# A change to a kernel

A Trainium2 kernel in raw Bass. Each change is traced through the code before it is run; then its result is given, and at the end why.

## The inputs

From the reference program:

~~~python
D_MODEL = 1024
BATCH = 1
SEQ = 512
DEPTH = 2
CTX_LEN = 256
GRID_W = 64
BLOCK = 128
WINDOW = 128
ROPE_BASE = 10000.0
EPS = 1e-6
NEG_INF = -1e30
H_A = 8
HKV_A = 2
G_A = H_A // HKV_A
HD_A = 64
SCALE_A = HD_A ** -0.5
H_B = 8
Q_LORA = 384
KV_LORA = 256
NOPE_B = 64
ROPE_B = 32
V_B = 64
SCALE_B = (NOPE_B + ROPE_B) ** -0.5
W_C = 512
CONV_K = 3
W_BRANCH = 512
IN_SIZES = (H_A * HD_A, HKV_A * HD_A, HKV_A * HD_A, W_BRANCH,
            Q_LORA, KV_LORA, ROPE_B, W_BRANCH,
            W_C, W_C, W_C, W_BRANCH,
            D_MODEL, D_MODEL, D_MODEL)
D_IN = sum(IN_SIZES)
HEAD_DIM = 64
Q_BLOCK = 128
NEG_BIG = -1e30
F_MIN = 1e-6
A_HEADS = 6
A_KV_HEADS = 2
ROPE_THETA = 10000.0
B_HEADS = 4
B_KEY_DIM = 64
B_CHUNK = 64
C_HEADS = 6
C_KV_HEADS = 2
C_BRANCHES = ((128, 1), (512, 4), (2048, 16))
D_FF = 2816
CONV_W = 3
A_W = A_HEADS * HEAD_DIM
B_W = B_HEADS * HEAD_DIM
B_K = B_HEADS * B_KEY_DIM
C_W = C_HEADS * HEAD_DIM
MIX_W = A_W + B_W + C_W
IN_W = sum(SPLITS)
def setup_inputs(seed=0):
    out = dict(first_inputs(seed))
    for name, value in second_inputs(seed + 1).items():
        if name != "x":
            out[name + "_2"] = value
    return out
def setup_inputs(seed=0):
    import zlib
    import numpy as np
    out = dict(_drawn_inputs(seed))
    spreads = {}
    factors = {'sink': 8.0,
     'g_qa': 8.0,
     'g_kva': 8.0,
     'b_ada_2': 2.681,
     'norm_g_2': 4.975,
     'a_q_norm_2': 8.0,
     'a_k_norm_2': 8.0,
     'b_out_norm_2': 8.0,
     'c_q_norm_2': 8.0,
     'c_k_norm_2': 8.0,
     'conv_b_2': 7.842}
    for name, (base, spread) in spreads.items():
        noise = np.random.default_rng([zlib.crc32(name.encode()), seed]).standard_normal(out[name].shape)
        drawn = base * np.exp(spread * noise) if base else spread * noise
        out[name] = jnp.asarray(drawn.astype(out[name].dtype))
    for name, factor in factors.items():
        out[name] = (out[name] * factor).astype(out[name].dtype)
    return out
~~~

## The kernel

This version passes the check below. Parts that the changes do not touch are left out, as marked.

~~~python
import numpy as np
import concourse.bass as bass
from concourse import mybir
from contextlib import ExitStack
F32 = mybir.dt.float32
F32R = mybir.dt.float32r
I32 = mybir.dt.int32
ALU = mybir.AluOpType
ACT = mybir.ActivationFunctionType
AX = mybir.AxisListType
P = 128
DM = 1024
KD = DM // P
SEQ = 512
CTX = 256
NT = SEQ + CTX
NXB = SEQ // P
NTB = NT // P
DEPTH = 2
# ... lines 20 to 27 left out
IN2 = dict(aq=0, ak=384, av=512, bq=640, bff=896, bfb=1152, bi=1408, bg=1664,
# ... lines 29 to 31 left out
HEADS_2 = 6
# ... lines 33 to 39 stand in the diff
    def add(name, key, source, start, n):
        rows.append((name, key, source, start, n))
# ... lines 42 to 61 left out
    batches, used = [], P + 1
    column = {}
    for name, key, source, start, n in rows:
# ... lines 65 to 71 left out
VECTOR_BATCHES, COLUMN = vector_rows()
VCOLS = P * len(VECTOR_BATCHES)
# ... lines 74 to 79 left out
    ident = np.eye(P, dtype=np.float32)
    ones = np.ones((P, P), np.float32)
# ... lines 82 to 90 left out
    rows = SEQ // 64
    def joint(rot_dim):
        row, col, inv = rope_tables(None, rot_dim // 2, rows)
# ... lines 94 to 101 left out
    after = np.where(k <= q, 0.0, NEG).astype(np.float32)
    one = np.concatenate([ident, ones, blocks, rotation(P, 64), rotation(P, 32), prev, after,
                          np.cos(ang_a), np.sin(ang_a), np.cos(ang_b), np.sin(ang_b)], 1)
    row, col, inv = rope_tables(None, 32, rows)
# ... lines 106 to 109 left out
    count = np.zeros(d.shape, np.float64)
# ... lines 111 to 123 left out
CHUNK = 1024
# ... lines 125 to 129 left out
MERGE_ROWS = (rows_of(*[("mod1", 0, c) for c in range(FIRST_CHUNKS, MOD1_CHUNKS)], *[("mod1", 1, c) for c in range(MOD1_CHUNKS)]),
# ... lines 131 to 135 left out
        self.known, self.events, self.count = known, {}, {}
    def up(self, sem, key=None):
        n = self.count[sem.name] = self.count.get(sem.name, 0) + 1
        if key is not None:
            assert (sem.name, key) not in self.events, (sem.name, key)
            self.events[sem.name, key] = n
        return sem, 1
    def at(self, sem, key):
        if sem.name.startswith("evacuated"):
            return self.events["use", key]
        return self.known[sem.name, key] if self.known else 1
    def slot(self, key):
        return self.events["slot", key]
def program(nc, D, out, known, stop=None):
    led = Ledger(known)
    up, at = led.up, led.at
    ctx = ExitStack()
    with ctx:
        BASE = 16544
        ctx.enter_context(nc.sbuf_tensor("arena", [P, int(ARENA_KB * 256)], F32))
        def place(name, shape, kb, dt=F32):
            return nc.alloc_sbuf_tensor_at(name, shape, dt, offset=BASE + int(kb * 1024))
        XT = place("XT", [P, KD, NT], 0)
        R0 = 24
# ... lines 160 to 168 left out
        RAWK = WK + 60
        NRAW, NWS = 3, 2
        RAW = [place(f"RAW{i}", [P, 1024], RAWK + 4 * i) for i in range(NRAW)]
        WH = [place(f"WH{i}", [P, 1024], RAWK + 12 + 4 * i, F32R) for i in range(NWS)]
        WL = [place(f"WL{i}", [P, 1024], RAWK + 20 + 4 * i, F32R) for i in range(NWS)]
        GV = [place(f"GV{i}", [P, NT], RAWK + 28 + 3 * i) for i in range(2)]
        CK = RAWK + 34
        VEC = place("VEC", [P, VCOLS], CK)
        CK += VCOLS * 4 / 1024
        CONST = place("CONST", [P, 7 * P], CK)
# ... lines 179 to 181 left out
        ident, ones, blockones, rot_a, rot_32, mask_prev, mask_next = (CONST[:, i * P:(i + 1) * P] for i in range(7))
# ... lines 183 to 186 left out
        MOD2 = [place(f"MOD2{i}", [P, 48], CK + .1875 * i) for i in range(2)]; CK += .375
        MOD1 = [MOD1, MOD1b]
        SCG = place("SCG", [P, KD, 2], CK); CK += .0625
        SC = place("SC", [P, 24], CK); CK += .125
        CS = place("CS", [P, 24], CK); CK += .125
        GG = place("GG", [P, KD, 2], CK); CK += .0625
        LB = place("LB", [P, 32], CK); CK += .125
        SMALL = place("SMALL", [P, 64], CK); CK += .25
        epsb = place("epsb", [P, 8], CK); CK += .0625
        NMAX = place("NMAX", [P, 48], CK); CK += .1875
        RSUM = place("RSUM", [P, 48], CK); CK += .1875
# ... lines 198 to 203 stand in the diff
        YL = place("YL", [P, 4, NT], WK + 12, F32R)
# ... lines 205 to 221 left out
        QA = place("QA", [P, 4, NT], MA + 33)
        KA = place("KA", [P, NT], MA + 45)
# ... lines 224 to 246 left out
        VROWS = place("VROWS", [P, len(VECTOR_BATCHES) * P], MA + 77)
# ... lines 248 to 251 left out
        HH2 = place("HH2", [P, KD, SEQ], R0, F32R)
        HL2 = place("HL2", [P, KD, SEQ], R0 + 16, F32R)
# ... lines 254 to 260 left out
        SQ2 = [place(f"SQ2{i}", [P, SEQ], R0 + 124 + 2 * i) for i in range(2)]
        ACC2 = place("ACC2", [P, SEQ], R0 + 128)
        RSTD2 = place("RSTD2", [P, SEQ], R0 + 130)
        QN2 = dict(a=place("QNA", [P, 4, SEQ], B0), c=place("QNC", [P, 4, SEQ], B0 + 8))
        VN2 = dict(a=place("VNA", [P, NXB, P], R0 + 60), c=place("VNC", [P, NXB, P], R0 + 62))
        YU2 = place("YU2", [P, 3, SEQ], B0 + 16)
        P2 = [[place(f"P2{i}{h}", [P, SEQ], B0 + 22 + 4 * i + 2 * h) for h in range(2)] for i in range(2)]
# ... lines 268 to 273 stand in the diff
        KK = place("KK", [P, 4, SEQ], B0 + 24)
        QH = place("QH", [P, 2, SEQ], B0 + 32)
        VH = place("VH", [P, NXB, 256], B0 + 36)
# ... lines 277 to 295 left out
        psum = [ctx.enter_context(nc.psum_tensor(f"ps{g}", [P, 1024], F32)) for g in range(4)]
        def sem(name):
            return ctx.enter_context(nc.semaphore(name))
        product_ready = sem("product_ready")
        evacuated = [sem(f"evacuated{g}") for g in range(4)]
        loaded = [sem(f"loaded{i}") for i in range(NRAW)]
        w_high = sem("w_high")
        w_low = sem("w_low")
        split_value = sem("split_value")
        split_high = sem("split_high")
        split_low = sem("split_low")
        norm_low = sem("norm_low")
        act_step = sem("act_step")
        dve_step = sem("dve_step")
        pool_step = sem("pool_step")
        const_in = sem("const_in")
        x_in = [sem(f"x_in{tb}") for tb in range(NTB)]
        rope_in = sem("rope_in")
        vec_in = sem("vec_in")
        vec0_in = sem("vec0_in")
        mod_in = [sem(f"mod_in{i}") for i in range(4 * FIRST_CHUNKS)]
        out_done = sem("out_done")
        const2_in = sem("const2_in")
        masks_in = sem("masks_in")
        mod_summed = sem("mod_summed")
        bias_in = sem("bias_in")
        to_act = sem("to_act")
        to_pe = sem("to_pe")
        to_pool = sem("to_pool")
        act_out = sem("act_out")
        probs_ready = sem("probs_ready")
        pool_out = sem("pool_out")
        units = []
# ... lines 329 to 344 left out
        def vec(name, key, i=0):
            c = COLUMN[name, key] + i
            return VEC[:, c:c + 1]
# ... lines 348 to 382 left out
        def vectors_of(chunk):
            return (0, 1) if chunk[0] == "mod1" else (2,)
# ... lines 385 to 401 left out
        def sum_tile(chunk, v):
            if (chunk, 0) in FEED_ROWS + ATTENTION_ROWS:
                n = (FEED_ROWS + ATTENTION_ROWS).index((chunk, 0)) // KD % 2
                return XT[:, 4 * n:4 * n + 4, SEQ:NT]
            slot = v if chunk[0] == "mod1" else chunk[2] % 2
            return MSUM[slot][:, :].rearrange("p (a b) -> p a b", a=4)
# ... lines 408 to 411 left out
        FIRST_UNITS = [("bff", 0), ("bfb", 0), ("bff", 1), ("bfb", 1), ("bg", 0), ("bg", 1), ("bq", 0)]
# ... lines 413 to 419 left out
            return ((0, 1), (2,), (3,), (0,), (1,), (2, 3))[s % SPAN]
# ... lines 421 to 426 stand in the diff
# ... lines 427 to 445 left out
        def _(pe):
# ... lines 447 to 449 left out
            def open_group(key, g=None):
                if g is None:
                    if group[0] % 4 == held[0]:
                        group[0] += 1
                    g = group[0] % 4
                    group[0] += 1
                led.events["slot", key] = g
                if uses[g]:
                    pe.wait_ge(evacuated[g], uses[g])
                uses[g] += 1
                led.events["use", key] = uses[g]
                return psum[g]
# ... lines 462 to 468 left out
            def given_back(key):
                led.events["unit_used", key] = led.count[product_ready.name]
            def channels(ps, unit, kt, c0, width, H, L, T, k0=0, first=True, last=True, stride=P, new=None,
                         midway=None):
                wh, wl = unit
                for k in range(kt):
                    if midway is not None and k == kt // 2:
                        midway()
                    if new is not None:
                        pe.wait_ge(low_done(new(k0 + k)), at(low_done(new(k0 + k)), new(k0 + k)))
                    w = [x[:, k * stride + c0:k * stride + c0 + width] for x in (wh, wl)]
                    for i, (a, b) in enumerate(((w[0], H), (w[0], L), (w[1], H))):
                        for t0, tn in segs(T):
                            ins = nc.tensor.matmul(ps[0:width, t0:t0 + tn], a, b[:, k0 + k, t0:t0 + tn],
                                                   start=first and k == 0 and i == 0,
                                                   stop=last and k == kt - 1 and i == 2)
                return ins
# ... lines 486 to 495 left out
            def gemm1(l, name, j, col, T, new=None, pieces=None, piece=64):
# ... lines 497 to 499 left out
                channels(ps, unit, KD, 0, P, HH, HL, T, new=new).then_inc(*up(product_ready, (l, name, j)))
                given_back((l, name, j))
            def modulation_units(rows):
                for chunk, k in rows:
                    name, l, c = chunk
                    source = "w_mod" if name == "mod1" else "w_ada_2"
                    key = chunk + (k,)
                    led.events["unit", key] = len(units)
                    units.append((key, [(source, l * DM + k * P, 1, c * CHUNK, CHUNK, CHUNK)], False))
# ... lines 509 to 522 stand in the diff
                for t0, tn in segs(T):
                    ins = nc.tensor.matmul(ps[:, t0:t0 + tn], mat, acc[:, t0:t0 + tn], start=True, stop=True)
                ins.then_inc(*up(product_ready, key))
            def sum_squares(key, n, sq, T):
                ps = open_group(key)
                for i in range(n):
                    pe.wait_ge(act_out, at(act_out, (key, "sq", i)))
# ... lines 530 to 533 left out
            def column_sums(ps, x, weight, T, first, last):
                for tb in range(T // P):
                    ins = nc.tensor.matmul(ps[:, tb:tb + 1], x[:, tb * P:(tb + 1) * P], weight[:, 0:1],
                                           start=first and tb == 0, stop=last and tb == T // P - 1)
                return ins
# ... lines 539 to 560 left out
            def sum_accumulated(key, acc, sq, T, unit):
                ps = open_group(key)
                pe.wait_ge(to_pe, at(to_pe, key))
                column_sums(ps, acc, ones, T, True, False)
                pe.wait_ge(act_out, at(act_out, (key, "sq", KD - 1)))
                column_sums(ps, sq[(KD - 1) % 2], ones, T, False, True).then_inc(*up(product_ready, key))
                spread_rows(key, ps, T, unit)
                keep_going(ps, unit, 6)
# ... lines 569 to 576 left out
            def two_units(keys, first, load, H, L, T, new):
                pair = [first, take(keys[1], load)]
                groups = [open_group(key) for key in keys]
                for i in range(KD + LAG):
                    for n, k in ((0, i), (1, i - LAG)):
                        if not 0 <= k < KD:
                            continue
                        if n == 0:
                            pe.wait_ge(norm_low, at(norm_low, new(k)))
                        w = [x[:, k * P:(k + 1) * P] for x in pair[n]]
                        for t, (a, b) in enumerate(((w[0], H), (w[0], L), (w[1], H))):
                            for t0, tn in segs(T):
                                ins = nc.tensor.matmul(groups[n][:, t0:t0 + tn], a, b[:, k, t0:t0 + tn],
                                                       start=k == 0 and t == 0, stop=k == KD - 1 and t == 2)
# ... lines 591 to 596 stand in the diff
                name, j = FIRST_UNITS[n]
                return [("w_in_2", l * DM, KD, IN2[name] + j * P, P, P)]
            def up_load(l, s):
                return [("w_up_2", l * DM, KD, s * DFF, P, P)]
# ... lines 601 to 923 left out
            def w_in2(l, name, j):
                a = name[0]
                if name in ("aq", "cq") and j < 3:
                    pieces = [IN2[name] + j * 64, IN2[name] + (j + 3) * 64]
                    loads = [("w_in_2", l * DM, KD, c, 64, P, 64 * i) for i, c in enumerate(pieces)]
                else:
                    col = IN2[a + "k"] if name in ("aq", "cq") else IN2[a + "v"] if name in ("avch", "cvch") else \
# ... lines 931 to 940 stand in the diff
# ... lines 941 to 1020 left out
            def pair_attention(l, a):
# ... lines 1022 to 1063 left out
                for n in range(N + 2):
# ... lines 1065 to 1072 left out
                        values(n - 2)
# ... lines 1074 to 1083 stand in the diff
                        n = level_number(s)
# ... lines 1085 to 1113 left out
                    for tb in range(NXB):
# ... lines 1115 to 1118 left out
                        for n, (x, stride, b, s_c) in enumerate(parts):
                            for h in range(2):
                                col = (2 * t + h) * 64
# ... lines 1122 to 1129 left out
                for _ in other:
                    pass
            def mixed_key(l, k):
                return ("2", l, "mix", "aaabbccc"[k], (0, 1, 2, 0, 1, 0, 1, 2)[k])
# ... lines 1134 to 1141 stand in the diff
                pe.wait_ge(to_pe, at(to_pe, ("c", l, "inv")))
                for j in range(3):
                    if j == 2:
                        pe.wait_ge(act_out, at(act_out, ("c", l, "sums", 2)))
                    yN_spread(l, "c", j, open_group(("2", l, "cyN", j), j))
                for m in range(KD):
                    unit = take(("2", l, "wout", m), [("w_out_2", l * DM, KD, m * P, P, P)])
                    ps = open_group(("2", l, "out", m))
                    channels(ps, unit, KD, 0, P, XH2, XL2, SEQ, new=None if m else lambda k: mixed_key(l, k)).then_inc(
# ... lines 1151 to 1165 stand in the diff
                        modulation_columns(feed_rows(l, j, s))
                for m in range(KD):
                    ps = open_group(("2", l, "down", m))
                    for i, (k0, kt) in enumerate(((0, 8), (8, 8), (16, 6))):
                        unit = take(("2", l, "down", m, i), [("w_down_2", l * DFF + k0 * P, kt, m * P, P, P)])
                        ins = channels(ps, unit, kt, 0, P, FH, FL, SEQ, k0=k0, first=i == 0, last=i == 2,
                                       new=None if m else lambda k: ("2", l, "f", k))
# ... lines 1173 to 1277 left out
        for n, (key, loads, split) in enumerate(units):
# ... lines 1279 to 1281 left out
            def ahead(key, by=1):
                upto = min(w_index(key) + by, len(split_units) - 1)
                while done[0] <= upto:
                    emit(done[0])
                    done[0] += 1
            return ahead
        @block.scalar
        def _(act):
# ... lines 1290 to 1299 left out
            def ready(key):
                act.wait_ge(product_ready, at(product_ready, key))
                return psum[led.slot(key)]
            def freed(key):
                return up(evacuated[led.slot(key)], key)
            def value_is_there(n_key, source=None):
                if source:
                    act.wait_ge(evacuated[led.slot(source)], at(evacuated[led.slot(source)], source))
                else:
                    act.wait_ge(split_value, at(split_value, n_key))
# ... lines 1310 to 1539 left out
            def square2(l, i, k, wait, summed_by):
# ... lines 1541 to 1551 stand in the diff
            def head_root(l, c0, c1, scale, eps):
                for a in ("a", "c"):
                    for j in range(4):
                        c = head_columns(a, j)
                        if c0 <= c.start and c.stop <= c1:
                            value_is_there(None, ("2", l, a, j, "sum"))
                return A(HSUM[:, c0:c1], HSUM[:, c0:c1], ACT.Sqrt, bias=epsb[:, eps:eps + 1], scale=scale)
            def beside_attention(l, a, n):
                if a == "a" and n == 0:
# ... lines 1561 to 1566 left out
                    A(HSUM[:, 64:80], psum[led.slot(key)][:, 0:16], ACT.Sqrt, bias=epsb[:, 0:1],
                      scale=1.0 / 64).then_inc(*freed(key))
# ... lines 1569 to 1574 left out
            def pair_attention(l, a):
                N = len(PAIRS)
                for n in range(N + 3):
# ... lines 1578 to 1584 left out
                    if n < N:
                        key = (a, l, n, "s")
                        for h in range(2):
# ... lines 1588 to 1595 left out
                            ins = A(P2[n % 2][h][:, :], src, ACT.Exp, bias=NMAX[:, c:c + 1],
                                    scale=-1.0 if a == "c" else 1.0, accum_out=RSUM[:, c:c + 1])
                            ins.then_inc(*(freed(key) if a == "a" and h else up(probs_ready, (a, l, n, h))))
                    if n >= 6 and (n - 6) % NXB == 0:
                        j = (n - 6) // NXB
                        act.wait_ge(product_ready, at(product_ready, (a, l, NXB * j + 3, "o")))
                        A(YU2[:, j, :], pair_sums(j), ACT.Copy).then_inc(*up(act_out, (a, l, "sums", j)))
            def first_units(l):
# ... lines 1604 to 1609 stand in the diff
                    elif name == "bg":
                        A(SZ2[j][:, :], ps[:, 0:SEQ], ACT.Silu).then_inc(*freed(key))
                    else:
                        A(QH[:, j, :], ps[:, 0:SEQ], ACT.Copy).then_inc(*freed(key))
                    if (name, j) == ("bfb", 1):
                        for e, n in enumerate((0, 2, 1, 3)):
                            act.wait_ge(to_act, at(to_act, ("2", l, "f", n)))
                            A(LF[e][:, :], FS[:, n, :], ACT.Ln).then_inc(*up(act_out, ("2", l, "lf", n)))
            def beside_kept(l, name, j):
# ... lines 1619 to 1622 left out
                if name[-2:] == "ch":
                    dst = VCHX[{"bi0ch": 0, "bi1ch": 1, "avch": 0, "cvch": 1}[name]]
# ... lines 1625 to 1702 left out
            def second_layer(l):
                if l == 0:
                    for k in range(KD):
                        if k == KD - 1:
                            keep_wide(("2", l, "n", 0), RSTD2, SEQ)
                        square2(l, 0, k, lambda k: act.wait_ge(dve_step, at(dve_step, (1, "x", k))), "tiles")
                norm2(l, 0)
                recurrence(l)
                ahead(("2", l, "wout", 0))
                pair_attention(l, "a")
# ... lines 1713 to 1739 stand in the diff
                    if l + 1 < DEPTH:
# ... lines 1741 to 1746 stand in the diff
                    if stop == ("second", l):
                        break
            for tb in range(NXB):
                key = ("outT", tb)
                ps = ready(key)
                A(XOUT[:, tb, :], ps[:, 0:DM], ACT.Copy).then_inc(*up(act_out, key))
        @block.gpsimd
        def _(pool):
            def split_weights(s):
# ... lines 1756 to 1759 left out
                used = used_columns(units[n])
# ... lines 1761 to 1854 left out
        def _(dve):
            V = nc.vector
            def ready(key):
                dve.wait_ge(product_ready, at(product_ready, key))
                return psum[led.slot(key)]
            def freed(key):
                return up(evacuated[led.slot(key)], key)
            def own(key):
                dve.wait_ge(evacuated[led.slot(key)], at(evacuated[led.slot(key)], key))
            def step(ins, key=None):
                s, _ = up(dve_step, key)
                ins.then_inc(s, 1)
                dve.wait_ge(s, led.count[s.name])
# ... lines 1868 to 1888 left out
            def inverse_columns(key, T):
                own(key)
                V.reciprocal(RCOL[:, 0:T // P], RCOL[:, 0:T // P]).then_inc(*up(to_pe, (key, "rows")))
# ... lines 1892 to 1894 left out
            def apply_norm(keys, x, scale, shift, rstd, H, L, T, rows=None):
# ... lines 1896 to 1898 left out
                def low(k):
                    dve.wait_ge(split_high, at(split_high, keys[k]))
# ... lines 1901 to 1903 left out
                    ins.then_inc(*up(norm_low, keys[k]))
                for k in range(KD):
                    gv = value_of[k] = value(keys[k])
                    for s, (t0, tn) in enumerate(segs(T)):
# ... lines 1908 to 1913 stand in the diff
                        ins.then_inc(*valued(keys[k]))
                        dve.wait_ge(split_value, led.count[split_value.name])
# ... lines 1916 to 1955 left out
            def modulation_rows(rows):
                for chunk, k in rows:
# ... lines 1958 to 1961 left out
                    for v, vector in enumerate(vectors_of(chunk)):
                        total, c = sum_tile(chunk, v), CS[:, KD * vector + k:KD * vector + k + 1]
                        done = up(mod_summed, key) if v == len(vectors_of(chunk)) - 1 else up(dve_step)
                        if k == 0:
                            V.tensor_scalar(total, row, c, None, ALU.mult).then_inc(*done)
                        else:
                            V.scalar_tensor_tensor(total, row, c, total, ALU.mult, ALU.add).then_inc(*done)
                    dve.wait_ge(dve_step, led.count[dve_step.name])
                    dve.wait_ge(mod_summed, led.count[mod_summed.name])
# ... lines 1971 to 1989 stand in the diff
# ... lines 1990 to 2203 left out
            for l in range(DEPTH):
# ... lines 2205 to 2218 stand in the diff
                dve.wait_ge(const2_in, 16)
# ... lines 2220 to 2225 left out
                dve.wait_ge(to_pe, led.count[to_pe.name])
# ... lines 2227 to 2321 left out
            def cross_operands(l, s):
# ... lines 2323 to 2337 left out
                dve.wait_ge(to_pe, led.count[to_pe.name])
            def total(l, t):
# ... lines 2340 to 2344 left out
            def recurrence(l):
                step(V.memset(ONE_ROW[:, :], 1.0))
# ... lines 2347 to 2353 stand in the diff
                    dve.wait_ge(to_act, led.count[to_act.name])
                    step(V.tensor_scalar(KK[:, n, :], f, -1.0, 1.0, ALU.mult, ALU.add))
                for e, n in enumerate((0, 2, 1, 3)):
# ... lines 2357 to 2391 left out
            def second_layer(l):
# ... lines 2393 to 2397 left out
                for j in range(3):
                    key = ("2", l, "cyN", j)
                    ps = ready(key)
                    gv = value(("2", l, "mix", "c", j))
# ... lines 2402 to 2407 stand in the diff
                    x = XT[:, m, 0:SEQ]
                    V.scalar_tensor_tensor(x, ps[:, 0:SEQ], MOD2[l][:, 16 + m:17 + m], x, ALU.mult, ALU.add).then_inc(
                        *freed(key))
# ... lines 2411 to 2416 stand in the diff
                for j in range(KF):
                    for s in range(2):
                        key = ("2", l, "up", j, s)
# ... lines 2420 to 2431 stand in the diff
                    dve.wait_ge(act_out, at(act_out, ("2", l, "silu", j)))
                    gv = value(("2", l, "f", j))
                    V.tensor_tensor(gv[:, 0:SEQ], UA[:, :], UB[:, :], ALU.mult).then_inc(*valued(("2", l, "f", j)))
# ... lines 2435 to 2440 stand in the diff
                    ps = psum[led.slot(key)]
                    x = XT[:, m, 0:SEQ]
                    V.scalar_tensor_tensor(x, ps[:, 0:SEQ], MOD2[l][:, 40 + m:41 + m], x, ALU.mult, ALU.add).then_inc(
                        *freed(key))
# ... lines 2445 to 2450 stand in the diff
                            modulation_rows(feed_rows_down(l, m + 1, i))
            if stop is None or stop[0] == "second":
                for l in range(DEPTH):
# ... lines 2454 to 2480 left out
    _, counts = build({})
    nc, _ = build(counts)
    r = run(nc, [arrays], core_ids=[0])
    return np.asarray(r.results[0]["out"]).reshape(1, SEQ, DM)
~~~

## The check

Each version is built for the chip and then run in the instruction-level simulator with its race detector on. The run must end, and the outputs must be finite and agree with the reference within bounds. A version can fail by a data race, a semaphore race, a deadlock, NaN or inf, wrong values, a read of memory that it has not written, or a refusal by the build. The simulator fills memory that was never written with NaN and refuses most reads of bytes that still belong to an earlier tile.

## Change 1, to the kernel above

~~~diff
--- before.py
+++ after.py
@@ -33,7 +33,7 @@
 A_ROWS, B_ROWS = 384, 256
 F_MIN = 1e-6
 LEVELS = (4, 8, 16, 32, 64)
-LAG = 3
+LAG, LATE_LAG = 3, 5
 WIDE = KD - 2
 def vector_rows():
     rows = []
@@ -198,6 +198,8 @@
         RINV = place("RINV", [P, 48], CK); CK += .1875
         RINVB = place("RINVB", [P, 48], CK); CK += .1875
         NSINK = place("NSINK", [P, DEPTH * HEADS_A], CK); CK += .0625
+        SHIFT2 = place("SHIFT2", [P, KD, 2], CK, F32R); CK += .0625
+        WSHIFT = place("WSHIFT", [P, 2], CK); CK += .03125
         assert CK <= ARENA_KB, CK
         RCOL = SMALL[:, 0:7]
         YH = place("YH", [P, 4, NT], WK, F32R)
@@ -268,6 +270,7 @@
         PT2 = [[place(f"PT2{i}{h}", [P, SEQ], B0 + 30 + 4 * i + 2 * h) for h in range(2)] for i in range(2)]
         S2 = [[place(f"S2{i}{h}", [P, SEQ], B0 + 38 + 4 * i + 2 * h) for h in range(2)] for i in range(2)]
         CBIAS = place("CBIAS", [P, HEADS_2 * 896], B0 + 46)
+        UT = [place(f"UT{i}", [P, SEQ], R0 + 116 + 2 * i) for i in range(2)]
         free_columns = [XT[:, 2 * i:2 * i + 2, SEQ:NT] for i in range(4)]
         VCHX, SS2 = free_columns[0:2], free_columns[2:4]
         FS = place("FS", [P, 4, SEQ], B0 + 16)
@@ -421,6 +424,14 @@
         def head_columns(a, j):
             c = {"a": 0, "c": 32, "b": 64}[a] + 8 * j
             return slice(c, c + 8)
+        LATE = [("2", l, "n", i) for l, i in ((0, 1), (1, 0), (1, 1))]
+        def late_unit(key):
+            return (key[2:] in (("up", 0, 0), ("up", 0, 1)) or key[:2] == ("2", 1) and key[2:] in FIRST_UNITS[0:2])
+        def late_keys(norm):
+            _, l, _, i = norm
+            return [("2", l, "up", 0, s) for s in range(2)] if i else [("2", l) + FIRST_UNITS[n] for n in range(2)]
+        def kept_late(key):
+            return UT[key[4]][:, :] if key[2] == "up" else FS[:, 2 * (key[2] == "bfb"), :]
         def halved(x):
             return x.rearrange("p (a b) -> p a b", a=2)
         def of_tokens(x, tb):
@@ -509,14 +520,12 @@
             def modulation_columns(rows):
                 for chunk in completed(rows):
                     pe.wait_ge(mod_summed, at(mod_summed, chunk + (KD - 1,)))
-                    ps = open_group(chunk)
                     for v in range(len(vectors_of(chunk))):
-                        total = sum_tile(chunk, v)
+                        ps, total = open_group((chunk, v)), sum_tile(chunk, v)
                         for j in range(CHUNK // P):
-                            c = v * CHUNK // P + j
-                            ins = nc.tensor.matmul(ps[:, c:c + 1], total[:, j // 2, j % 2 * P:j % 2 * P + P],
-                                                   ones[:, 0:1], start=True, stop=True)
-                    ins.then_inc(*up(product_ready, chunk))
+                            ins = nc.tensor.transpose(ps[:, j * P:(j + 1) * P], total[:, j // 2, j % 2 * P:j % 2 * P + P],
+                                                      ident)
+                        ins.then_inc(*up(product_ready, (chunk, v)))
             def norm_sum(key, acc, T, mat=ones):
                 pe.wait_ge(to_pe, at(to_pe, key))
                 ps = open_group(key)
@@ -591,6 +600,47 @@
                         if k == KD - 1:
                             ins.then_inc(*up(product_ready, keys[n]))
                             given_back(keys[n])
+            def late_units(norm, first, load, acc, sq, H, L):
+                keys = late_keys(norm)
+                units.append((keys[1], load, True))
+                led.events["unit", keys[1]] = len(units) - 1
+                n_split = sum(1 for u in units if u[2])
+                pair = [first, (WH[(n_split - 1) % NWS], WL[(n_split - 1) % NWS])]
+                total, spread = open_group(norm), open_group((norm, "rows"))
+                groups = [open_group(key) for key in keys]
+                for i in range(KD + LATE_LAG):
+                    for n, k in ((0, i), (1, i - LATE_LAG)):
+                        if not 0 <= k < KD:
+                            continue
+                        if n == 0:
+                            pe.wait_ge(norm_low, at(norm_low, (norm, "first", k)))
+                            if k == 0:
+                                pe.wait_ge(to_pe, at(to_pe, (norm, "shift")))
+                        elif k == 0:
+                            pe.wait_ge(w_low, n_split)
+                        w = [x[:, k * P:(k + 1) * P] for x in pair[n]]
+                        for t, weight in enumerate(w):
+                            nc.tensor.matmul(groups[n][:, 512:514], weight, SHIFT2[:, k, :], start=k == 0 and t == 0,
+                                             stop=k == KD - 1 and t == 1)
+                        for t, (a, b) in enumerate(((w[0], H), (w[0], L), (w[1], H))):
+                            ins = nc.tensor.matmul(groups[n][:, 0:SEQ], a, b[:, k, 0:SEQ],
+                                                   start=k == 0 and t == 0, stop=k == KD - 1 and t == 2)
+                        if k == KD - 1:
+                            ins.then_inc(*up(product_ready, keys[n]))
+                            given_back(keys[n])
+                        elif n == 1:
+                            ins.then_inc(*up(product_ready, (norm, "used", k)))
+                    if i == 2:
+                        pe.wait_ge(to_pe, at(to_pe, norm))
+                        column_sums(total, acc, ones, SEQ, True, False)
+                        pe.wait_ge(act_out, at(act_out, (norm, "sq", KD - 1)))
+                        column_sums(total, sq[(KD - 1) % 2], ones, SEQ, False, True).then_inc(*up(product_ready, norm))
+                    if i == LATE_LAG - 1:
+                        pe.wait_ge(to_pe, at(to_pe, (norm, "rows")))
+                        for tb in range(NXB):
+                            ins = nc.tensor.matmul(spread[:, tb * P:(tb + 1) * P], RCOL[:, tb:tb + 1].to_broadcast([P, P]),
+                                                   ident, start=True, stop=True)
+                        ins.then_inc(*up(product_ready, (norm, "rows")))
             def qlb_load(l, j):
                 return [("w_in", l * DM, KD, IN1["qlb"] + j * P, P, P)]
             def first_load(l, n):
@@ -931,10 +981,10 @@
                         IN2["bi"] + int(name[2]) * P if name[:2] == "bi" else IN2[name] + j * P
                     loads = [("w_in_2", l * DM, KD, col, P, P)]
                 return take(("2", l, name, j), loads)
-            def gemm2(l, name, j):
+            def gemm2(l, name, j, new=None):
                 unit = w_in2(l, name, j)
                 ps = open_group(("2", l, name, j))
-                channels(ps, unit, KD, 0, P, HH2, HL2, SEQ).then_inc(*up(product_ready, ("2", l, name, j)))
+                channels(ps, unit, KD, 0, P, HH2, HL2, SEQ, new=new).then_inc(*up(product_ready, ("2", l, name, j)))
                 given_back(("2", l, name, j))
             def turned(l, name, j):
                 a = name[0]
@@ -1074,10 +1124,13 @@
                     if n:
                         beside_attention(l, a, n)
             def recurrence(l, first):
-                two_units([("2", l) + FIRST_UNITS[n] for n in range(2)], first, first_load(l, 1), HH2, HL2, SEQ,
-                          lambda k: ("2", l, "h", 0, k))
-                for name, j in FIRST_UNITS[2:]:
-                    gemm2(l, name, j)
+                if l == 0:
+                    two_units([("2", l) + FIRST_UNITS[n] for n in range(2)], first, first_load(l, 1), HH2, HL2, SEQ,
+                              lambda k: ("2", l, "h", 0, k))
+                else:
+                    late_units(("2", l, "n", 0), first, first_load(l, 1), ACC2, SQ2, HH2, HL2)
+                for n, (name, j) in enumerate(FIRST_UNITS[2:]):
+                    gemm2(l, name, j, None if n or l == 0 else lambda k: ("2", l, "h", 0, k))
                 other = beside(l)
                 for s, (t, d, i) in enumerate(ITEMS):
                     if not is_cross(s):
@@ -1134,8 +1187,6 @@
             def second_layer(l, first):
                 if l == 0:
                     sum_tiles(("2", l, "n", 0), SQ2, RSTD2, SEQ, first)
-                else:
-                    sum_accumulated(("2", l, "n", 0), ACC2, SQ2, SEQ, first)
                 recurrence(l, first)
                 pair_attention(l, "a")
                 pair_attention(l, "c")
@@ -1151,15 +1202,14 @@
                         *up(product_ready, ("2", l, "out", m)))
                     given_back(("2", l, "wout", m))
                 first = take(("2", l, "up", 0, 0), up_load(l, 0))
-                sum_accumulated(("2", l, "n", 1), ACC2, SQ2, SEQ, first)
-                two_units([("2", l, "up", 0, s) for s in range(2)], first, up_load(l, 1), HH2, HL2, SEQ,
-                          lambda k: ("2", l, "h", 1, k))
+                late_units(("2", l, "n", 1), first, up_load(l, 1), ACC2, SQ2, HH2, HL2)
                 for j in range(KF):
                     for s in range(2):
                         if j:
                             unit = take(("2", l, "up", j, s), [("w_up_2", l * DM, KD, s * DFF + j * P, P, P)])
                             ps = open_group(("2", l, "up", j, s))
-                            channels(ps, unit, KD, 0, P, HH2, HL2, SEQ).then_inc(
+                            channels(ps, unit, KD, 0, P, HH2, HL2, SEQ,
+                                     new=(lambda k: ("2", l, "h", 1, k)) if (j, s) == (1, 0) else None).then_inc(
                                 *up(product_ready, ("2", l, "up", j, s)))
                             given_back(("2", l, "up", j, s))
                         modulation_units(feed_rows(l, j, s))
@@ -1541,11 +1591,30 @@
                 key = ("2", l, "n", i)
                 wait(k)
                 square(key, k, XT[:, k, 0:SEQ], SQ2, SEQ, summed_by).then_inc(*up(act_out, (key, "sq", k)))
+            def late_shift(norm):
+                _, l, _, i = norm
+                act.wait_ge(dve_step, at(dve_step, (norm, "scale")))
+                A(SHIFT2[:, :, 0], MOD2[l][:, 24 * i:24 * i + KD], ACT.Copy).then_inc(*up(act_out, (norm, "shift")))
+            def late_high(norm, k):
+                A(HH2[:, k, :], XT[:, k, 0:SEQ], ACT.Copy, scale=SC[:, k:k + 1]).then_inc(*up(act_out, (norm, "hi", k)))
             def norm2(l, i):
                 key = ("2", l, "n", i)
+                first = ("2", l, "up", 0, 0) if i else ("2", l) + FIRST_UNITS[0]
+                if key in LATE:
+                    ahead(first)
+                    late_high(key, KD - 1)
                 root_columns(key, SEQ, DM)
-                ahead(("2", l, "up", 0, 0) if i else ("2", l) + FIRST_UNITS[0])
+                if key in LATE:
+                    rows = ready((key, "rows"))
+                    A(RSTD2[:, :], rows[:, 0:SEQ], ACT.Copy).then_inc(*up(act_out, (key, "kept")))
+                else:
+                    ahead(first)
                 for k in range(KD):
+                    if key in LATE:
+                        if k == KD // 2:
+                            ahead(first, 2)
+                        used = (key, "used", k) if k < KD - 1 else late_keys(key)[1]
+                        act.wait_ge(product_ready, at(product_ready, used))
                     high_shifted(("2", l, "h", i, k), HH2[:, k, :], SEQ,
                                  lambda s: MOD2[l][:, 24 * i + k:24 * i + k + 1],
                                  (key, "rows") if k == KD - 1 else None)
@@ -1604,6 +1673,10 @@
                 for name, j in FIRST_UNITS:
                     key = ("2", l, name, j)
                     ahead(key, 2 if (name, j) == FIRST_UNITS[0] else 1)
+                    if late_unit(key):
+                        act.wait_ge(to_act, at(to_act, (key, "late")))
+                        A(kept_late(key), kept_late(key), ACT.Sigmoid).then_inc(*up(act_out, (key, "late")))
+                        continue
                     ps = ready(key)
                     if name in ("bff", "bfb"):
                         A(FS[:, 2 * (name == "bfb") + j, :], ps[:, 0:SEQ], ACT.Sigmoid).then_inc(*freed(key))
@@ -1713,27 +1786,39 @@
                 pair_attention(l, "c")
                 for j in range(3):
                     high(("2", l, "mix", "c", j), XH2[:, 5 + j, :], SEQ, ("2", l, "cyN", j))
+                late_shift(("2", l, "n", 1))
                 for m in range(KD):
                     ahead(("2", l, "wout", m))
                     if m == KD - 1:
                         load_root()
                     square2(l, 1, m, lambda k: value_is_there(None, ("2", l, "out", k)), "DVE")
+                    if m < KD - 1:
+                        late_high(("2", l, "n", 1), m)
                 norm2(l, 1)
                 for j in range(KF):
                     for s in range(2):
                         key = ("2", l, "up", j, s)
                         ahead(key, 1 if j or s else 2)
                         U = (UA, UB)[s]
-                        ps = ready(key)
+                        if late_unit(key):
+                            act.wait_ge(to_act, at(to_act, (key, "late")))
+                            ps = kept_late(key)
+                        else:
+                            ps = ready(key)
                         if j:
                             act.wait_ge(split_value, at(split_value, ("2", l, "f", j - 1)))
                         c = s * KF + j
                         A(U[:, :], ps[:, 0:SEQ], ACT.Identity, bias=vec("conv_b", l, c),
                           scale=vec("conv2", (l, 1), c)).then_inc(*up(act_out, ("2", l, "u", j, s)))
                     ahead(key, 2)
-                    value_is_there(None, ("2", l, "up", j, 0))
+                    if j:
+                        value_is_there(None, ("2", l, "up", j, 0))
+                    else:
+                        act.wait_ge(dve_step, at(dve_step, (("2", l, "up", j, 0), "taps")))
                     A(UA[:, :], UA[:, :], ACT.Silu).then_inc(*up(act_out, ("2", l, "silu", j)))
                     high(("2", l, "f", j), FH[:, j, :], SEQ)
+                if l + 1 < DEPTH:
+                    late_shift(("2", l + 1, "n", 0))
                 for m in range(KD):
                     for i in range(3):
                         ahead(("2", l, "down", m, i))
@@ -1741,6 +1826,8 @@
                         if m == KD - 1:
                             load_root()
                         square2(l + 1, 0, m, lambda k: value_is_there(None, ("2", l, "down", k)), "DVE")
+                        if m < KD - 1:
+                            late_high(("2", l + 1, "n", 0), m)
             if stop is None or stop[0] == "second":
                 for l in range(DEPTH):
                     second_layer(l)
@@ -1908,6 +1995,8 @@
                         ins = V.scalar_tensor_tensor(gv[:, t0:t0 + tn], x[:, k, t0:t0 + tn], scale(k, s),
                                                      rstd[:, t0:t0 + tn], ALU.mult, ALU.mult)
                     if rows and k == KD - 1:
+                        if rows[0] in LATE:
+                            dve.wait_ge(act_out, at(act_out, (rows[0], "kept")))
                         ins.then_inc(*freed(rows))
                         own(rows)
                     else:
@@ -1971,19 +2060,17 @@
             def modulation_biases(rows):
                 for chunk in completed(rows):
                     name, l, c = chunk
-                    ps = ready(chunk)
                     per = CHUNK // P
+                    sums = SMALL[:, 64 - per:64]
                     for v in range(len(vectors_of(chunk))):
                         dst = MOD1[l][:, c * per:(c + 1) * per, v] if name == "mod1" else \
                             MOD2[l][:, c * per:(c + 1) * per]
                         col = COLUMN["b_mod" if name == "mod1" else "b_ada", l] + c * per
-                        ins = V.tensor_tensor(dst, ps[:, v * per:(v + 1) * per], VEC[:, col:col + per], ALU.add)
-                        if v == len(vectors_of(chunk)) - 1:
-                            ins.then_inc(*freed(chunk))
-                        else:
-                            ins.then_inc(*up(dve_step))
-                    own(chunk)
-                    dve.wait_ge(dve_step, led.count[dve_step.name])
+                        ps = ready((chunk, v))
+                        V.tensor_reduce(sums, ps[:, :].rearrange("p (j t) -> p j t", t=P), AX.X, ALU.add).then_inc(
+                            *freed((chunk, v)))
+                        own((chunk, v))
+                        step(V.tensor_tensor(dst, sums, VEC[:, col:col + per], ALU.add))
             def first_modulation():
                 for n in range(2 * FIRST_CHUNKS):
                     key = ("mod1", 0, "rows", n)
@@ -2205,14 +2292,41 @@
                 first_layer(l)
                 if stop == ("first", l):
                     break
+            def late_scale(norm):
+                _, l, _, i = norm
+                gain = VEC[:, COLUMN["norm2", l] + KD * i:COLUMN["norm2", l] + KD * (i + 1)]
+                step(V.scalar_tensor_tensor(SC[:, 0:KD], MOD2[l][:, 24 * i + KD:24 * i + 2 * KD], 1.0, gain,
+                                            ALU.add, ALU.mult), (norm, "scale"))
+                dve.wait_ge(act_out, at(act_out, (norm, "shift")))
+                V.tensor_tensor(SHIFT2[:, :, 1], MOD2[l][:, 24 * i:24 * i + KD], SHIFT2[:, :, 0].bitcast(F32),
+                                ALU.subtract).then_inc(*up(to_pe, (norm, "shift")))
+            def late_low(norm, k):
+                dve.wait_ge(act_out, at(act_out, (norm, "hi", k)))
+                V.scalar_tensor_tensor(HL2[:, k, :], XT[:, k, 0:SEQ], SC[:, k:k + 1], HH2[:, k, :].bitcast(F32),
+                                       ALU.mult, ALU.subtract).then_inc(*up(norm_low, (norm, "first", k)))
+            def late_value(norm, key, n):
+                ps, kept = ready(key), kept_late(key)
+                step(V.tensor_copy(WSHIFT[:, 0:1], ps[:, 512:513]))
+                step(V.tensor_tensor(WSHIFT[:, 0:1], WSHIFT[:, 0:1], ps[:, 513:514], ALU.add))
+                V.tensor_tensor(kept, ps[:, 0:SEQ], RSTD2[:, :], ALU.mult).then_inc(*freed(key))
+                own(key)
+                V.tensor_scalar(kept, kept, WSHIFT[:, 0:1], None, ALU.add).then_inc(*up(to_act, (key, "late")))
+                dve.wait_ge(to_act, led.count[to_act.name])
             def norm2(l, i):
                 gain = VEC[:, COLUMN["norm2", l] + KD * i:COLUMN["norm2", l] + KD * (i + 1)]
-                step(V.scalar_tensor_tensor(SC[:, 0:KD], MOD2[l][:, 24 * i + KD:24 * i + 2 * KD], 1.0, gain,
-                                            ALU.add, ALU.mult))
-                inverse_columns(("2", l, "n", i), SEQ)
+                norm = ("2", l, "n", i)
+                if norm in LATE:
+                    late_low(norm, KD - 1)
+                else:
+                    step(V.scalar_tensor_tensor(SC[:, 0:KD], MOD2[l][:, 24 * i + KD:24 * i + 2 * KD], 1.0, gain,
+                                                ALU.add, ALU.mult))
+                inverse_columns(norm, SEQ)
                 apply_norm([("2", l, "h", i, k) for k in range(KD)], XT, lambda k, s: SC[:, k:k + 1],
                            lambda k, s: MOD2[l][:, 24 * i + k:24 * i + k + 1], None, HH2, HL2, SEQ,
-                           (("2", l, "n", i), "rows"))
+                           (norm, "rows"))
+                if norm in LATE:
+                    for n, key in enumerate(late_keys(norm)):
+                        late_value(norm, key, n)
             def turn2(l, j):
                 x = QN2["a"][:, j, :]
                 own(("2", l, "aq", j))
@@ -2347,7 +2461,11 @@
                 lbv = LB[:, 24 + 4 * l:28 + 4 * l]
                 step(V.tensor_scalar(SMALL[:, 8:12], lbv, -1.0, 1.0, ALU.mult, ALU.add))
                 for n in (0, 2, 1, 3):
-                    own(("2", l, ("bff", "bfb")[n // 2], n % 2))
+                    key = ("2", l, ("bff", "bfb")[n // 2], n % 2)
+                    if late_unit(key):
+                        dve.wait_ge(act_out, at(act_out, (key, "late")))
+                    else:
+                        own(key)
                     f = FS[:, n, :]
                     step(V.tensor_scalar(f, f, SMALL[:, 8 + n:9 + n], lbv[:, n:n + 1], ALU.mult, ALU.add))
                     V.tensor_scalar(f, f, F_MIN, None, ALU.max).then_inc(*up(to_act, ("2", l, "f", n)))
@@ -2402,6 +2520,7 @@
                     dve.wait_ge(act_out, at(act_out, ("c", l, "sums", j)))
                     V.tensor_tensor(gv[:, 0:SEQ], ps[:, 0:SEQ], YU2[:, j, :], ALU.mult).then_inc(*freed(key))
                     own(key)
+                late_scale(("2", l, "n", 1))
                 for m in range(KD):
                     key = ("2", l, "out", m)
                     ps = ready(key)
@@ -2411,6 +2530,8 @@
                     own(key)
                     if m >= 2:
                         add_square(("2", l, "n", 1), m - 1, KD, ACC2, SQ2, SEQ)
+                    if m:
+                        late_low(("2", l, "n", 1), m - 1)
                 norm2(l, 1)
                 modulation_rows(feed_rows(l, 0, 0))
                 modulation_rows(feed_rows(l, 0, 1))
@@ -2420,12 +2541,16 @@
                         U = (UA, UB)[s]
                         c = s * KF + j
                         dve.wait_ge(act_out, at(act_out, ("2", l, "u", j, s)))
-                        ps = psum[led.slot(key)]
+                        ps = kept_late(key) if late_unit(key) else psum[led.slot(key)]
                         step(V.scalar_tensor_tensor(U[:, 1:SEQ], ps[:, 0:SEQ - 1], vec("conv2", (l, 0), c), U[:, 1:SEQ],
                                                     ALU.mult, ALU.add))
-                        V.scalar_tensor_tensor(U[:, 0:SEQ - 1], ps[:, 1:SEQ], vec("conv2", (l, 2), c), U[:, 0:SEQ - 1],
-                                               ALU.mult, ALU.add).then_inc(*freed(key))
-                        own(key)
+                        ins = V.scalar_tensor_tensor(U[:, 0:SEQ - 1], ps[:, 1:SEQ], vec("conv2", (l, 2), c),
+                                                     U[:, 0:SEQ - 1], ALU.mult, ALU.add)
+                        if late_unit(key):
+                            step(ins, (key, "taps"))
+                        else:
+                            ins.then_inc(*freed(key))
+                            own(key)
                         modulation_biases(feed_rows(l, j, s))
                         if j + 1 < KF:
                             modulation_rows(feed_rows(l, j + 1, s))
@@ -2435,6 +2560,8 @@
                     dve.wait_ge(split_value, led.count[split_value.name])
                 for i in range(2):
                     modulation_rows(feed_rows_down(l, 0, i))
+                if l + 1 < DEPTH:
+                    late_scale(("2", l + 1, "n", 0))
                 for m in range(KD):
                     key = ("2", l, "down", m)
                     dve.wait_ge(product_ready, at(product_ready, ("2", l, "down", m, 2)))
@@ -2445,6 +2572,8 @@
                     own(key)
                     if m >= 2 and l + 1 < DEPTH:
                         add_square(("2", l + 1, "n", 0), m - 1, KD, ACC2, SQ2, SEQ)
+                    if m and l + 1 < DEPTH:
+                        late_low(("2", l + 1, "n", 0), m - 1)
                     for i in range(2):
                         modulation_biases(feed_rows_down(l, m, i))
                         if m + 1 < KD:
~~~

### Trace

1. Hunks in order.
- `LATE_LAG` = 5.
- `SHIFT2` (F32R, 64 B), `WSHIFT` (8 B) and `UT` (2 x 2 KiB at R0+116).
- `LATE`, `late_unit`, `late_keys` and `kept_late`.
- `modulation_columns`: one PSUM group per vector, transposes over 1024 columns.
- PE `late_units`: four groups, `norm_low`, `to_pe`, `w_low`, `product_ready`. `gemm2` gains `new`. `recurrence` and `second_layer` are rerouted, and up (1,0) gets waits.
- ACT: `late_shift`, `late_high`, a `kept` copy into `RSTD2`, waits on `used`, and the `late` branches.
- DVE: a wait on `kept`, `tensor_reduce` into `SMALL[:, 56:64]`, `late_scale`, `late_low`, `late_value`, and the `taps` step.

2. Space. `CK` grows by .09375 KiB under `assert CK <= ARENA_KB`. `ARENA_KB`, `WK` and the table widths are left out, so no total can be formed. `SHIFT2` needs 8*2*4 = 64 B and gets 64. `WSHIFT` needs 8 B and gets 32.

3. Modulation. For each v, eight transposes write `ps[:, j*P:(j+1)*P]`, that is 0..1023, two banks of one group, each transpose inside one bank. Row p of block j holds column j*128+p of the total over the old partitions. `rearrange("p (j t) -> p j t", t=P)` summed over X gives eight column sums, as the ones matmul did. Both operands are fp32. The DVE frees the group, waits by `own`, and then `step` adds the bias. `SMALL[:, 56:64]` meets `RCOL` (0:7) and 8:12 nowhere; other users are left out. Keys `(chunk, v)` match in `open_group`, `up`, `ready` and `freed`. With two vectors the PE may wait for a slot, but nothing the DVE needs for v=0 lies behind it.

4. Group count. `late_units` opens `total`, `spread` and two groups, so all four slots. Eight `out` groups come first; the opens wait for the evacuations of out 4, 5, 6 and 7, which the DVE gives without needing late products. Could a held slot make the fourth open return to `total`? That needs `held[0]` set outside attention. Its updates are not printed, so this stays unproved.

5. PE loop by hand.
- i=0: waits `norm_low` first 0 and `to_pe` shift, then two-column matmuls into 512:514 (bank 1) and the main product into 0:512 (bank 0).
- The start flags clear separate banks, and each bank has its own start at k=0, t=0.
- i=2: waits `to_pe` norm and square 7, writes `total`.
- i=4: waits `to_pe` rows, writes `spread`.
- i=5: n=1, k=0 waits `w_low, n_split`.
- i=7: keys[0] finishes. i=12: keys[1] finishes.

6. Does this cycle with ACT? ACT in `norm2` does `ahead(first)` (splits keys[1] into the slot of wout 7), then high 7, then the root, which needs `total` from i=2. Of the low parts, that needs only those up to k=2, issued in the out loop. At i=4 the PE needs `inverse_columns`, which the DVE issues after `late_low(7)`, fed by high 7. After the rows copy, k=0 waits `used` 0 from i=5. At k=4 `ahead(first, 2)` needs keys[0] given back at i=7, and the PE gets there without any second-pass low. No cycle among these.

7. Does the third split also need a RAW slot? `NRAW` is 3. After up(0,0) and up(0,1) come feed rows, then up(1,0). With one row per (j, s), up(1,0) is four units after up(0,0) and takes up(0,1)'s slot, already split. Two rows in one place would make it wait for the DVE's `modulation_rows`, behind `norm2`. `feed_rows` is left out; over 44 + 16 places one row each looks natural.

8. HH2 overwrites. First pass: `late_high` for m follows `square2`'s wait on out m (or down m). All projections from HH2 precede those products on the PE. `XH2`'s address is not printed; it has to coexist with HH2 while the out products run, since `late_high` writes HH2 there. Second pass: ACT waits `used` k, and at k=7 keys[1], before `high_shifted`. The DVE's low waits `split_high`, so HL2 follows as well.

9. Values. The product is W(SC·x), times rstd, plus W·shift. `SHIFT2` holds the rounded shift and its remainder, both multiplied by both weight halves; `WSHIFT` adds the two columns. Each DVE op has one PSUM input. The writers are ordered: DVE scale step, ACT column 0, DVE column 1, `to_pe` shift. `late_scale` for layer 1 now reads `MOD2[1][:, 0:16]` before the down loop, while `feed_rows_down` still completes chunks there. If chunk 0 or 1 completed in that loop the scale would be stale; the row lists are left out. In ascending order the 44 up-phase places cover chunks 0 and 1.

10. The `kept` wait. `dve.wait_ge(act_out, ... "kept")` comes after `ins` is issued, so the attached `freed(rows)` does not wait for it. Can the PE refill `spread` while ACT copies? The last DVE op reuses one of two GV buffers, whose earlier low needs `split_high` of an earlier k, issued by ACT after the copy. The PSUM page says ACT is strict FIFO, so the release follows the copy anyway. `late_value` reads RSTD2 after the explicit wait.

11. In the same place, ACT's `A(RSTD2[:, :], rows[:, 0:SEQ], ACT.Copy)` and the DVE's k=0 op both start on product (norm, "rows") and read one bank. The Trainium skill's PSUM page counts two engines' reads of one bank as a collision. Nothing orders the pair. Both are reads, so no bytes conflict; a detector that judges by writes would stay quiet. This is the riskiest access.

12. UT and FS. `late_value` writes UT after keys[0] is complete, hence after attention and out. Readers wait `to_act`, and silu waits `taps` for up (0,0). Later FL writes near R0+116, if they overlap, come at j near 20, long after j=0. FS slots 0 and 2 match n=0 and n=2 in `recurrence`, which waits ACT's `late` sigmoid. FH reads end before keys[0] is ready.

13. Weighing. No certain fault appears in the printed lines. The possible ones rank: the unordered PSUM reads of the rows bank (B), a space or slot problem hidden in left-out lines (H or D), and MOD2 timing (F). The riskiest new access is the overwrite of HH2 under the lagged unit, closed by `act.wait_ge(product_ready, at(product_ready, used))`. The forecast is a pass, with the shared bank read as the main doubt.

Verdict before the run: it passes the check (chance of passing: 66 in 100).

### Result

The version failed with a data race.

~~~text
PsumBankConflict: PSUM bank conflict (core 0): DVE READ(ps2) and the earlier Activation READ(ps2) both use PSUM bank 4, partitions 0-31, and nothing orders them: the earlier instruction is Activation instruction #1005 and engine DVE is only synchronized with Activation instructions through #1004.
Prior Instruction I-21767 : ACT Activation wait:S[product_ready]>=917 out=[dt.float32@RSTD2_171_set:[[512, 128], [1, 512]]] in=[dt.float32@ps2_set:[[1024, 128], [1, 512]], 0, 1, 0] func=ActivationFunctionType.Copy  update:S[act_out]++1
Current Instruction I-27484 : DVE TensorScalarPtr wait:S[split_low]>=57 out=[dt.float32@GV0_64_set:[[768, 128], [1, 512]]] in=[dt.float32@XT_49_set:[[6144, 128], [1, 512]], dt.float32@SC_75_set:[[24, 128], [1, 1]], dt.float32@ps2_set:[[1024, 128], [1, 512]]] op0=AluOpType.mult reverse0=False op1=AluOpType.mult reverse1=False apply_transpose=False is_tensor_scalar_addr=False is_scalar_tensor_tensor=True is_tensor_tensor_scan=False negate_second_output=False  update:S[split_value]++1
~~~

## Trying a fix

Steps 10 and 11 found it: the unordered reads of the rows bank are Activation I-21767, the copy into `RSTD2` from ps2, and DVE I-27484, writing GV0 from ps2. DVE is synchronized through Activation #1004; #1005 is needed. The `kept` wait comes at k=7, after every read; it must precede k=0.

~~~diff
--- before.py
+++ after.py
@@ -1996,6 +1996,4 @@
                                                      rstd[:, t0:t0 + tn], ALU.mult, ALU.mult)
                     if rows and k == KD - 1:
-                        if rows[0] in LATE:
-                            dve.wait_ge(act_out, at(act_out, (rows[0], "kept")))
                         ins.then_inc(*freed(rows))
                         own(rows)
@@ -2322,4 +2320,6 @@
                                                 ALU.add, ALU.mult))
                 inverse_columns(norm, SEQ)
+                if norm in LATE:
+                    dve.wait_ge(act_out, at(act_out, (norm, "kept")))
                 apply_norm([("2", l, "h", i, k) for k in range(KD)], XT, lambda k, s: SC[:, k:k + 1],
                            lambda k, s: MOD2[l][:, 24 * i + k:24 * i + k + 1], None, HH2, HL2, SEQ,
~~~

The DVE now waits for `kept` before `apply_norm`, so all its reads of the rows bank and the release of the group follow the copy. The copy needs the root, the PE's spread and `inverse_columns`, all issued without later DVE work, so no cycle arises. No count or space changes. `late_value` keeps its order on `RSTD2`. The remaining risk is a second fault in left-out lines, such as `MOD2` timing or overlapping space; a pass is likelier. Chance of passing: 81 in 100.

The patched version failed with a data race.

~~~text
RaceCondition: Single-core race (core 0)
WRITE(GV0_64) without proper synchronization with prior op READ(GV0_64) which is DVE instruction #1191, but this WRITE is only synchronized with DVE instructions through #1190.
Prior Instruction I-27491 : DVE TensorScalarPtr wait:S[split_high]>=83 out=[dt.float32r@HL2_161_set:[[4096, 128], [1, 512]]] in=[dt.float32@GV0_64_set:[[768, 128], [1, 512]], dt.float32@MOD20_72_set+24:[[48, 128], [1, 1]], dt.float32@HH2_160_set:[[4096, 128], [1, 512]]] op0=AluOpType.add reverse0=False op1=AluOpType.subtract reverse1=False apply_transpose=False is_tensor_scalar_addr=False is_scalar_tensor_tensor=True is_tensor_tensor_scan=False negate_second_output=False  update:S[norm_low]++1
[cut]
~~~

### A second try, on top of the first

The first fault is gone: the run passes the shared bank, and a second race that it hid shows. I-27491, DVE #1191, is `low(0)` of norm 1: it reads GV0 and `MOD20` at +24, writes HL2 and updates `norm_low`. The writer's own line is cut; the GV0 write is synchronized through #1190, likely the value write of k=1. With two GV buffers the writer is then the value of k=2, issued right after `low(0)`. The loop's wait on `split_value` after the k=1 value comes before `low(0)` is issued, so it does not cover that read. `value` is left out; likely it relied on a `norm_low` count that `late_low` now reaches early with eight more increments per norm. The repair must order every later GV write after the read. Waiting in `low`, on the ledger's current count, covers all k and the next user of the buffers.

~~~diff
--- before.py
+++ after.py
@@ -1990,4 +1990,5 @@
                                                      H[:, k, t0:t0 + tn].bitcast(F32), ALU.add, ALU.subtract)
                     ins.then_inc(*up(norm_low, keys[k]))
+                    dve.wait_ge(norm_low, led.count[norm_low.name])
                 for k in range(KD):
                     gv = value_of[k] = value(keys[k])
~~~

The wait names the count that the low's own increment reaches, and all printed increments of `norm_low` come from the DVE in program order, so the read of GV0 is complete before any later DVE write. It needs nothing beyond `split_high`, already awaited, so it adds no cycle, and it changes no count or space. The doubt is a left-out helper that counts `norm_low` itself and serves another engine, or a third fault in `MOD2` timing or placement. Chance of passing: 68 in 100.

The patched version passed the check.

The run confirms that both patches together leave no reported race; no chip ran them. Each hunk cures its own race, and the GV wait was not tried alone. That `value` relied on an early `norm_low` count is a guess at left-out lines, which the pass does not prove. Given up: DVE work beside the ACT copy, and overlap after each low in every call of `apply_norm`, including norms outside `LATE`.

## Why change 1 failed

The first fault is decided by the rule of the Trainium skill's PSUM page: ScalarE and VectorE reads of one bank and quadrant that overlap raise `PSUM_COLLISION`, mostly with wrong data. On hardware the values could be wrong whenever the two reads overlap (not run). The kernel before the change has no such copy in `norm2`; in the printed lines only DVE reads those rows there. DVE's `own(key)` in `inverse_columns` covers ACT up to the root, so the copy behind it stayed open.

The second fault follows the check's rule for a reused buffer, here for two DVE instructions on GV0: the DVE's write must be synchronized with the completion of its last read, even though one engine issues both. The message gives the read as DVE #1191 and the order as reaching #1190 only. The writer's line is cut and parts of `apply_norm` are left out, so it is inferred, not shown, that the writer is the k=2 value and that the order comes from the wait on `split_value` for the k=1 value. What ordered the pair before the change stands in left-out lines; the wait after the low's own `norm_low` increment now does.

The trace in hindsight. Step 11 reached the exact pair and wrote "Nothing orders the pair", then let it go with "a detector that judges by writes would stay quiet". That rule for the detector was assumed; the PSUM page it cited counts reads against reads. The printed facts sufficed: the `kept` wait only at k=7, and `own(key)` covering only the root.

Step 13 then contradicted step 11. It named the HH2 overwrite as riskiest and said that no certain fault appears, though a missing order between two printed instructions holds on every schedule. Step 10 looked at GV reuse only to argue for the slot's release. It did not ask what orders a DVE low's read before the DVE write two values later, where the second race lay; `value` is left out, so that could have been raised as a doubt, not settled.

The doubts about the slot held by `held[0]` and the timing of `MOD2` concern lines that the patched version leaves alone, and it passed.

To carry over. When a change lets a second engine access a PSUM bank and quadrant that another engine uses, at whatever address, find a wait that puts the first access of one engine after the completion of the accesses that the other makes before it. A shared wait on the producing matmul does not order the two readers against each other, and two reads still conflict. For a rotating buffer, also find the wait that covers its last reader, even on the same engine.
